# A change to a kernel

A Trainium2 kernel in raw Bass. Each change is traced through the code before it is run; then its result is given, and at the end why.

## The inputs

From the reference program:

~~~python
D_MODEL = 1024
BATCH = 1
SEQ = 128
DEPTH = 2
DEC_BATCH = 1
DEC_SEQ = 512
PAST_LEN = 256
GRID_W = 64
HEAD_DIM = 64
MIX_W = D_MODEL
H_A = 6
A_W = H_A * HEAD_DIM
H_B = 6
KV_B = 2
B_W = H_B * HEAD_DIM
H_C = 4
DIFF_HD = 32
C_W = H_C * 2 * DIFF_HD
CONV_W = 3
CHUNK = 64
Q_BLOCK = 128
ROPE_THETA = 10000.0
D_FF = 2816
N_EXP = 8
TOP_K = 2
D_FF_E = 1408
N_DENSE = (DEPTH + 1) // 2
N_MOE = DEPTH // 2
EPS = 1e-6
SPLIT_SIZES = (3 * A_W, A_W, 2 * H_A, 2 * H_A, B_W, KV_B * HEAD_DIM, KV_B * HEAD_DIM, C_W, C_W, C_W)
IN_COLS = 3 * A_W + A_W + 4 * H_A + B_W + 2 * KV_B * HEAD_DIM + 3 * C_W
kernel_name = 'hymba_deltanet_gqa_diff_dit_step'
~~~

The reference program's inputs, by name, type and shape:

~~~text
x_prompt: float32 [1, 128, 1024]
x_sample: float32 [1, 512, 1024]
state_delta: float32 [1, 2, 2, 6, 64, 64]
cache_gqa_k: float32 [1, 2, 256, 2, 64]
cache_gqa_v: float32 [1, 2, 256, 2, 64]
cache_diff_k: float32 [1, 2, 256, 4, 2, 32]
cache_diff_v: float32 [1, 2, 256, 4, 64]
c: float32 [1, 1024]
c_ctx: float32 [1024]
ada_w: float32 [2, 1024, 6144]
ada_b: float32 [2, 6144]
norm_mix: float32 [2, 1024]
norm_ffn: float32 [2, 1024]
w_in: float32 [2, 1024, 2968]
conv_w: float32 [2, 3, 1152]
dn_a_log: float32 [2, 2, 6]
dn_dt_bias: float32 [2, 2, 6]
dn_norm: float32 [2, 64]
gqa_q_norm: float32 [2, 64]
gqa_k_norm: float32 [2, 64]
diff_lambda: float32 [2, 4, 32]
diff_norm: float32 [2, 64]
w_out: float32 [2, 1024, 1024]
ffn_w_gu: float32 [1, 1024, 5632]
ffn_w_down: float32 [1, 2816, 1024]
moe_router: float32 [1, 1024, 8]
moe_w_gu: float32 [1, 8, 1024, 2816]
moe_w_down: float32 [1, 8, 1408, 1024]
final_norm: float32 [1024]
~~~

## The kernel

This version passes the check below. Parts that the changes do not touch are left out, as marked.

~~~python
import math
from contextlib import ExitStack, contextmanager
import numpy as np
import concourse.bass as bass
from concourse import mybir
F32 = mybir.dt.float32
I32 = mybir.dt.int32
U32 = mybir.dt.uint32
F32R = mybir.dt.float32r
ACT = mybir.ActivationFunctionType
ALU = mybir.AluOpType
AX = mybir.AxisListType
P = 128
D = 1024
KC = D // P
T = 640
NT = T // P
DEPTH = 2
HD = 64
HA = 6
# ... lines 21 to 33 left out
NE = 8
# ... lines 35 to 45 left out
class Chain:
    def __init__(self, eng, sem):
        self.eng, self.sem, self.n = eng, sem, 0
    def __call__(self, ins, wait=True):
        self.n += 1
        ins.then_inc(self.sem, 1)
        if wait:
            self.eng.wait_ge(self.sem, self.n)
@contextmanager
def stage(nc, names):
# ... lines 56 to 59 left out
    nc.clear_and_free_semaphores(list(sems.values()))
# ... lines 61 to 63 left out
def bcast_last(ap, n):
    return ap.unsqueeze(2).to_broadcast([ap.shape[0], ap.shape[1], n])
class Split:
    def __init__(self, k, scope, name, width, raw_slots, slots, tiles, sources, used=lambda n: ("w_used", n + 1),
# ... lines 68 to 78 left out
        count = [0] * raw_slots
# ... lines 80 to 100 left out
    def split_hi(self, act, s, n):
# ... lines 102 to 104 left out
        if n >= self.slots:
            sem, value = self.used(n - self.slots)
            act.wait_ge(s[sem], value)
        act.copy(self.hi[:, n % self.slots, 0:w], self.raw[:, q, 0:w]).then_inc(s["w_hi"], 1)
# ... lines 109 to 113 left out
class Kernel:
# ... lines 115 to 118 left out
        self.ps = ctx.enter_context(nc.psum_tensor("ps", [P, 8, 512], F32))
# ... lines 120 to 134 left out
    def prologue(self):
        nc, i, ps = self.nc, self.i, self.ps
# ... lines 137 to 140 left out
        with ExitStack() as scope:
# ... lines 142 to 146 left out
            modr = sb("mod_row", [P, 2, 512])
            cond = sb("cond_wide", [P, KC, 32])
# ... lines 149 to 153 left out
            with stage(nc, names) as (block, s):
# ... lines 155 to 181 left out
                def _(pool):
                    pool.memset(cond[:], 0.0).then_inc(s["cleared"], 1)
                @block.tensor
                def _(pe):
# ... lines 186 to 200 left out
                    pe.wait_ge(s["cond"], 1)
                    for q in range(NQ + 1):
                        if q < NQ:
                            if q >= 2:
                                pe.wait_ge(s["mod_row"], q - 1)
# ... lines 206 to 217 left out
                        if q:
                            pe.wait_ge(s["mod_row"], q)
# ... lines 220 to 226 left out
                def _(act):
                    act.wait_ge(s["cols_out"], 2)
                    act.wait_ge(s["cleared"], 1)
                    act.activation(cond[:, :, 0:2].rearrange("p k s -> p s k"),
                                   self.cols[:, 96:112].rearrange("p (s k) -> p s k", s=2),
                                   ACT.Silu).then_inc(s["cond"], 1)
# ... lines 233 to 237 left out
                    for q in range(NQ):
# ... lines 239 to 241 left out
                        act.copy(modr[:, q % 2, :], ps[:, q % 2, :]).then_inc(s["mod_row"], 1)
                @block.vector
                def _(dve):
# ... lines 245 to 260 left out
                    for q in range(NQ):
                        dve.wait_ge(s["mod_col"], q + 1)
                        dve.tensor_tensor(self.mod[:].rearrange("p l m k s -> p (l m k) s")[:, 16 * q:16 * q + 16, :]
# ... lines 264 to 266 left out
                                          .to_broadcast([P, 4, 4, 2]), ALU.add).then_inc(s["mod_sum"], 1)
# ... lines 268 to 275 left out
    def norm_programs(self, s, u, small, diag, mul, add, h=None, parts=None):
        ps, xT, sums = self.ps, self.xT, self.sums
# ... lines 278 to 280 left out
        def act_rest(act):
            for k in range(KC):
                act.wait_ge(s["scaled"], k + 1)
# ... lines 284 to 286 left out
                if parts:
                    act.wait_ge(s["moved"], 2 * k + 2)
                    act.copy(parts[0][:, k], u[:, k]).then_inc(s["n_hi"], 1)
# ... lines 290 to 292 left out
                dve.tensor_copy(small, sums[0]).then_inc(s["both"], 1)
                dve.wait_ge(s["both"], 1)
                dve.tensor_tensor(small, small, sums[1], ALU.add).then_inc(s["both"], 1)
# ... lines 296 to 303 left out
        def dve_rest(dve):
            dve.wait_ge(s["spread"], 1)
            halves = ps[:, 6:8, 0:T // 2]
            for k in range(KC + 1):
                if k < KC:
                    dve.tensor_tensor(u[:, k].rearrange("p (b n) -> p b n", b=2), xT[:, k].rearrange("p (b n) -> p b n", b=2), halves,
                                      ALU.mult).then_inc(s["scaled"], 1)
# ... lines 311 to 321 left out
        nc, i, ps = self.nc, self.i, self.ps
# ... lines 323 to 350 left out
    def in_proj(self, l, hhi, hlo):
        nc, i, ps, tm = self.nc, self.i, self.ps, self.tm
# ... lines 353 to 364 left out
        with ExitStack() as scope:
# ... lines 366 to 394 left out
            with stage(nc, names) as (block, s):
# ... lines 396 to 457 left out
                def _(pe):
# ... lines 459 to 471 left out
                    pe.wait_ge(s["scaled"], KC)
# ... lines 473 to 530 left out
                def _(act):
# ... lines 532 to 538 left out
                    for c in range(9):
# ... lines 540 to 543 left out
                        act.copy(pad[:, c + 1, at[1]:at[1] + T // 2 - P], ps[:, 2 * (c % 4), P:T // 2]).then_inc(s["fm_act"], 1)
                        if c:
                            silu(c - 1)
                    for q in range(20):
# ... lines 548 to 573 left out
                        if n < 3:
                            act.copy(tm[:, t, n * TMT:(n + 1) * TMT], ps[:, t, 0:TMT]).then_inc(s["tm_out"], 1)
# ... lines 576 to 585 left out
                def _(dve):
# ... lines 587 to 616 left out
                    qkv, bg, eg, glp = self.qkv, self.bg, self.eg, self.glp
# ... lines 618 to 667 left out
                    dve.tensor_tensor(eg[:, 1], eg[:, 1], bg[:, 0], ALU.mult).then_inc(s["half"], 1)
                    for j in range(2):
                        q = slice(64 * j, 64 * j + 64)
                        for a in range(2):
                            for half in range(2):
                                d = half ^ a
                                dve.tensor_copy(glp[q, a, :, 3 * d:3 * d + 3],
                                                eg[q, 2 + a, half].rearrange("p m (i j) -> p m i j", j=2)[:, :, :, j]
# ... lines 676 to 690 left out
    def delta_scan(self, l):
        nc, i, ps, qkv, bg = self.nc, self.i, self.ps, self.qkv, self.bg
        kqT, eg, glp, oA = self.kqT, self.eg, self.glp, self.oA
        W = HA * HD
        half_of = (slice(0, 64), slice(64, 128))
# ... lines 696 to 698 left out
        NU = len(units)
        SL = 3
        with ExitStack() as scope:
            def sb(name, shape, dt=F32):
                return scope.enter_context(nc.sbuf_tensor(f"{name}_{l}", shape, dt))
            MT = sb("MT", [P, NT, 2, HA, HD])
            AT = sb("AT", [P, NT, 2, HA, HD])
            XT = sb("XT", [P, 2, 2, HA, HD])
            F = sb("X_diag", [P, 2, 2, HA, HD])
            TF = sb("X_turned", [P, 2, HA, HD])
            Y = sb("Y", [P, 2, HA, HD])
            DT = sb("M_level", [P, 2, HA, HD])
            early = sb("G_decay", [P, 2 * D])
            G = early[:, 0:2 * W].rearrange("p (a h n) -> p a h n", a=2, h=HA)
# ... lines 713 to 719 stand in the diff
            z = sb("z", [P, 2, HA, HD])
            tq = self.rest[:, 1536:2304].rearrange("p (a h n) -> p a h n", a=2, h=HA)
            ob = sb("o_second", [P, NT, HA, HD])
            room = oA[:].rearrange("p t n -> p (t n)")
            tab = room[:, D:D + 512].rearrange("p (u n) -> p u n", u=2)
            cond = room[:, D + 512:D + 512 + 2 * KC + 32]
            prod = room[:, D + 560:D + 560 + 56 * 3]
            late = AT[:, 0:2].rearrange("p m a h n -> p (m a h n)")
            row = MT[:, 0].rearrange("p a h n -> p (a h n)")[:, 0:256]
            md, fd = self.diag_in, self.diag_out
            def ring(n):
                return early[:, n % SL * D:n % SL * D + D] if n % SL < 2 else room[:, 0:D] if n < 4 * KC else late[:, 0:D]
            def ox(q, t, a):
                return qkv[q, t, 0:HA, :] if a == 0 else ob[q, t]
            def tile(m, a, half):
                return m if a == half or m == 0 else NT - m
# ... lines 736 to 740 left out
            def pairs(ap):
                return ap.rearrange("p (i j) n -> p i j n", j=2)
            def v3(ap):
                return ap.rearrange("p (h d) -> p h d", d=HD)
            def head(ap, h, n=HD):
                return ap[:, h * n:(h + 1) * n]
# ... lines 747 to 759 stand in the diff
                def _(sp):
                    sp.dma_start(tab[0:96], i["sub_tab"].rearrange("a n -> (a n)").partition_broadcast(96)).then_inc(s["tab_in"], 16)
                    for j in range(2):
                        sp.dma_start(S[64 * j:64 * j + 64, 1], i["state_delta"][0, l].rearrange(
                            "d (h j) k v -> j k d h v", j=2)[j]).then_inc(s["s_in"], 16)
                    def bring_out(n):
                        for a in range(2):
                            sp.wait_ge(s["turned"], 2 * n + a + 1)
                            sp.wait_ge(s["mt"], 2 * n + a + 1)
                            sp.dma_start(rows(md, n, a, 1, a), qkv[half_of[a], n, 0:HA, :]).then_inc(s["m_out"], 16)
                            sp.dma_start(rows(md, n, a, 1, 1 - a), MT[half_of[1 - a], n, a]).then_inc(s["m_out"], 16)
# ... lines 771 to 776 left out
                    def bring_blocks(p):
# ... lines 778 to 780 left out
                        for half in range(2):
                            sp.dma_start(F[half_of[half], p % 2].rearrange("p a h n -> p (a h) n"), rows(fd, p, 0, 2, half)
# ... lines 783 to 791 left out
                    for p in range(2, NT):
                        bring_blocks(p)
                        if p == 2:
                            sp.wait_ge(s["s_new"], 2)
                            for j in range(2):
                                sp.dma_start(self.o["state"][0, l].rearrange("d (h j) k v -> j k d h v", j=2)[j],
                                             S[64 * j:64 * j + 64, 0]).then_inc(s["s_out"], 16)
                    sp.wait_ge(s["s_out"], 32)
                @block.gpsimd
                def _(pool):
                    together = Chain(pool, s["o_pool"])
                    def log_decay(n, a):
                        if n:
                            pool.wait_ge(s["dec"], 2 * n + a - 1)
                        pool.tensor_tensor(G[:, a], bcast_mid(self.comp(K_U + a), HA), bcast_last(bg[:, 1, a, n, :], HD), ALU.mult
                                           ).then_inc(s["g"], 1)
                    def mask(n, a):
                        pool.wait_ge(s["at"], 2 * n + a + 1)
                        pool.tensor_tensor(AT[:, n, a], AT[:, n, a], bcast_mid(self.comp(K_U + a), HA), ALU.mult
                                           ).then_inc(s["atm"], 1)
                    def level(m, a, lev, sem):
                        pool.tensor_tensor(DT[:, a], MT[:, m, a], bcast_mid(self.comp(K_LV + 2 * lev + a), HA), ALU.mult
                                           ).then_inc(s[sem], 1)
                    def keys(sc, a):
                        if sc:
                            pool.wait_ge(s["upd"], 2 * (sc - 1) + a + 1)
                        for half, q in enumerate(half_of):
                            pool.tensor_tensor(kd[q, a], qkv[q, tile(sc, a, half), HA:2 * HA, :], bcast_last(eg[q, 1, a, sc, :], HD),
                                               ALU.mult).then_inc(s["kd"], 1)
                            pool.wait_ge(s["kd"], 4 * sc + 2 * a + half + 1)
                    def total(t, half):
                        d0, d1 = (ox(half_of[half], t, half), ox(half_of[half], NT - t, 1 - half))
                        together(pool.tensor_tensor(v3(oA[half_of[half], t, 0:AW]), d0, d1, ALU.add))
                    log_decay(0, 0)
                    log_decay(0, 1)
                    pool.memset(cond[:, 2 * KC:], 0.0).then_inc(s["cleared"], 1)
                    for n in range(NT):
                        if n + 1 < NT:
                            log_decay(n + 1, 0)
# ... lines 831 to 837 stand in the diff
                        pool.wait_ge(s["mt"], a + 1)
                        level(0, a, 0, "dt4")
                    keys(0, 0)
                    keys(0, 1)
                    for p in range(NT + 1):
                        sc = p - 1
                        lev, scan = p < NT, sc >= 0
# ... lines 845 to 848 left out
                        if scan and sc + 1 < NT:
# ... lines 850 to 854 left out
                        if scan and sc + 1 < NT:
                            keys(sc + 1, 1)
                        if sc == 3:
                            pool.wait_ge(s["ada_mm"], 4 * KC)
                            pool.wait_ge(s["sub"], 30)
                            pool.wait_ge(s["o_sum"], 8)
                            together(pool.tensor_tensor(v3(oA[:, 0, 0:AW]), ox(slice(0, P), 0, 0), ox(slice(0, P), 0, 1), ALU.add))
# ... lines 862 to 864 left out
                        if sc == 4:
                            pool.wait_ge(s["ada_mm"], NU * KC)
                            pool.wait_ge(s["o_sum"], 9)
# ... lines 868 to 870 left out
                def _(pe):
                    quads = ((0, 0), (1, 1), (0, 1), (1, 0))
                    def decay(n, a):
# ... lines 874 to 877 left out
                        for q in half_of:
                            mm = pe.matmul(decays[a][q], self.comp(K_SL + a)[q], flat(G[q, a]), start=True, stop=True)
                        mm.then_inc(s["dec"], 1)
                    def kk(n, a):
                        u = 2 * n + a
                        if u >= 2:
                            pe.wait_ge(s["at"], u - 1)
                        for i_ in range(3):
                            for j, half in quads:
                                q, t, at = half_of[j], tile(n, a, half), half_of[half]
# ... lines 888 to 911 stand in the diff
                        pe.wait_ge(s["xt"], 2 * u + 2)
                        for h in range(HA):
                            for q in half_of:
                                mm = pe.matmul(head(solved[q], h), XT[q, sc % 2, a, h], t1[q, a, h], start=True, stop=True)
                        mm.then_inc(s["xt1"], 1)
                    def grow(sc, a):
                        u = 2 * sc + a
                        pe.wait_ge(s["z"], u + 1)
                        pe.wait_ge(s["kd"], 2 * u + 2)
                        if u:
                            pe.wait_ge(s["s_new"], u)
                        for i_ in range(3):
                            for half, j in quads:
                                q, h = half_of[half], 2 * i_ + j
                                mm = pe.matmul(head(grown[half_of[j], half ^ a], i_), kd[q, a, h], z[q, a, h],
                                               start=True, stop=True)
                        mm.then_inc(s["upd"], 1)
                    def attend(sc, a):
                        u = 2 * sc + a
                        pe.wait_ge(s["tq"], u + 1)
# ... lines 932 to 938 stand in the diff
                            for half, q in enumerate(half_of):
                                mm = pe.matmul(head(levels[a][q], h), DT[q, a, h], first(F[:, p % 2], TF, a, half)[:, h], start=True, stop=True)
                        mm.then_inc(s[sem], 1)
                    def modulate(u, k):
                        if u >= NU:
                            return
                        n = KC * u + k
                        if n == 0:
                            pe.wait_ge(s["cond"], 1)
                            pe.wait_ge(s["cleared"], 1)
                        if k == 0 and u >= 2:
                            pe.wait_ge(s["mod_row"], u - 1)
                        pe.wait_ge(s[f"ada_in{n % SL}"], 16 * (n // SL + 1))
                        for g in range(4):
                            mm = pe.matmul(modp[u % 2][32 * g:32 * g + 32], cond[:, 2 * k:2 * k + 32], ring(n)[:, g * 256:(g + 1) * 256],
                                           start=(k == 0), stop=(k == KC - 1))
                        mm.then_inc(s["ada_mm"], 1)
                    def turn_row(u):
                        if not 0 <= u < NU:
                            return
                        pe.wait_ge(s["mod_row"], u + 1)
                        if u:
                            pe.wait_ge(s["mod_sum"], u)
                        two = self.ident.rearrange("p (g r) -> p g r", g=4)[:, :, 0:2]
                        for c in range(2):
                            mm = pe.matmul(modt[:, 8 * c:8 * c + 8], row[:, c * P:(c + 1) * P], two, start=True, stop=True)
# ... lines 965 to 971 left out
                    for p in range(NT + 1):
                        sc = p - 1
                        lev, scan = p < NT, sc >= 0
                        if scan:
# ... lines 976 to 986 left out
                        if scan:
                            solve(sc, 0)
                        modulate(p, 2)
                        if lev:
                            for a in range(2):
                                pe.wait_ge(s["y4c"], 2 * p + a + 1)
                                for h in range(HA):
                                    for half, q in enumerate(half_of):
# ... lines 995 to 999 left out
                        if scan:
# ... lines 1001 to 1007 left out
                        if scan:
# ... lines 1009 to 1011 left out
                        if lev:
                            for a in range(2):
                                pe.wait_ge(s["y5c"], 2 * p + a + 1)
                                for h in range(HA):
                                    for half, q in enumerate(half_of):
                                        mm = pe.matmul(head(levels[a][q], h), Y[q, a, h], first(TF, F[:, p % 2], a, half)[:, h],
# ... lines 1018 to 1020 left out
                        if scan:
                            solve(sc, 1)
                        modulate(p, 7)
                        if scan:
# ... lines 1025 to 1027 left out
                        turn_row(NT)
                @block.scalar
                def _(act):
                    def values(sc, a):
                        if sc:
# ... lines 1033 to 1041 stand in the diff
                    def bring(n):
                        u, k = divmod(n, KC)
                        if u >= NU:
                            return
                        lay, m = units[u]
                        if n >= SL:
                            act.wait_ge(s["ada_mm"], n - SL + 1)
                        if n % SL == 2 and n >= 4 * KC:
                            act.wait_ge(s["av"], 4)
                        act.dma_start(ring(n), i["ada_w"][lay, k * P:(k + 1) * P, m * D:(m + 1) * D]
                                      ).then_inc(s[f"ada_in{n % SL}"], 16)
                    act.activation(cond[:, 0:2 * KC].rearrange("p (k s) -> p s k", s=2),
                                   self.cols[:, 96:112].rearrange("p (s k) -> p s k", s=2), ACT.Silu).then_inc(s["cond"], 1)
                    for n in range(NT):
                        for a in range(2):
                            u = 2 * n + a
                            act.wait_ge(s["dec"], u + 1)
                            if u >= 2:
# ... lines 1060 to 1068 stand in the diff
                    act.wait_ge(s["dec"], 2 * NT)
                    for n in range(SL):
                        bring(n)
                    for p in range(NT + 1):
                        sc = p - 1
                        lev, scan = p < NT, sc >= 0
                        if lev:
                            for a in range(2):
                                act.wait_ge(s["y4"], 2 * p + a + 1)
                                act.copy(flat(Y[:, a]), levels[a]).then_inc(s["y4c"], 1)
                        bring(KC * p + 3)
                        bring(KC * p + 4)
# ... lines 1081 to 1089 stand in the diff
                            for a in range(2):
                                act.wait_ge(s["y5"], 2 * p + a + 1)
                                act.copy(flat(Y[:, a]), levels[a]).then_inc(s["y5c"], 1)
                        if scan and sc + 1 < NT:
                            values(sc + 1, 0)
                        bring(KC * p + 8)
# ... lines 1096 to 1107 stand in the diff
                                act.wait_ge(s["mod_col"], p)
                            else:
                                act.wait_ge(s["dt5"], 2)
                            act.copy(row, modp[p % 2]).then_inc(s["mod_row"], 1)
                        bring(KC * p + 10)
                @block.vector
                def _(dve):
                    product = Chain(dve, s["prod"])
                    def form_pair(n, a):
                        u = 2 * n + a
                        dve.wait_ge(s["dexp"], u + 1)
                        dve.tensor_tensor(DD[:, a], DD[:, a], bcast_last(bg[:, 0, a, n, :], HD), ALU.mult).then_inc(s["ddb"], 1)
# ... lines 1120 to 1122 left out
                        dve.tensor_tensor(pairs(MT[:, n, a]), kq[:, 0], pairs(DD[:, a]), ALU.mult).then_inc(s["mt"], 1)
                        dve.tensor_tensor(pairs(AT[:, n, a]), kq[:, 1], pairs(DD[:, a]), ALU.mult).then_inc(s["at"], 1)
                        dve.wait_ge(s["mt"], u + 1)
                        q = half_of[a]
# ... lines 1127 to 1137 left out
                    def substitute(b, k):
# ... lines 1139 to 1141 left out
                        part_k = prod[0:96, 0:(n1 - n0) * (15 - k) * k].rearrange("p (m r c) -> p m r c", m=n1 - n0, c=k)
                        product(dve.tensor_tensor(part_k, w[:, :, k + 1:16, k:k + 1].to_broadcast(size),
                                                  w[:, :, k:k + 1, 0:k].to_broadcast(size), ALU.mult))
                        dve.tensor_tensor(w[:, :, k + 1:16, 0:k], w[:, :, k + 1:16, 0:k], part_k, ALU.add).then_inc(s["sub"], 1)
                        dve.wait_ge(s["sub"], 15 * b + k + 1)
# ... lines 1147 to 1168 stand in the diff
                        u, st = 2 * sc + a, 1 if sc else 0
                        dve.wait_ge(s["upd"], u + 1)
                        dve.wait_ge(s["sdec"], u + 1)
                        w = S[:, st].rearrange("p d i v -> p d (i v)")
                        dve.tensor_tensor(w, w, grown, ALU.add).then_inc(s["s_new"], 1)
                    def answer(sc, a):
# ... lines 1175 to 1181 stand in the diff
                        lay, m = units[u]
                        dve.wait_ge(s["mod_col"], u + 1)
                        dve.tensor_tensor(self.mod[:, lay, m].rearrange("p (g c) s -> p g c s", g=4),
                                          modt.rearrange("p (c g s) -> p g c s", c=2, g=4),
                                          self.cols[:, 48 * lay + 8 * m:][:, 0:8].rearrange("p (g c) -> p g c", g=4).unsqueeze(3)
                                          .to_broadcast([P, 4, 2, 2]), ALU.add).then_inc(s["mod_sum"], 1)
# ... lines 1188 to 1199 left out
                    for p in range(NT + 1):
                        sc = p - 1
                        lev, scan = p < NT, sc >= 0
# ... lines 1203 to 1208 left out
                        if scan:
# ... lines 1210 to 1214 left out
                        if lev:
                            for a in range(2):
                                u = 2 * p + a
                                dve.wait_ge(s["p4"], u + 1)
                                dve.tensor_tensor(flat(F[:, p % 2, a]), flat(F[:, p % 2, a]), levels[a], ALU.subtract).then_inc(s["sub4"], 1)
# ... lines 1220 to 1233 left out
                        if lev:
                            for a in range(2):
                                u = 2 * p + a
                                dve.wait_ge(s["p5"], u + 1)
                                if p >= 2:
                                    dve.wait_ge(s["xt1"], u - 3)
# ... lines 1240 to 1249 left out
                    dve.wait_ge(s["o_sum"], 10)
                    for t, half in ((1, 0), (4, 1)):
                        q = half_of[half]
                        dve.tensor_tensor(v3(oA[q, t, 0:AW]), ox(q, t, half), ox(q, NT - t, 1 - half), ALU.add
                                          ).then_inc(s["o_dve"], 1)
    def attention(self, l):
        nc, i, ps, tm, mixed, oC = self.nc, self.i, self.ps, self.tm, self.mixed, self.oC
# ... lines 1257 to 1260 left out
        with ExitStack() as scope:
# ... lines 1262 to 1273 left out
            with ExitStack() as inner:
# ... lines 1275 to 1303 left out
                with stage(nc, names) as (block, s):
# ... lines 1305 to 1371 left out
                    def _(act):
# ... lines 1373 to 1389 left out
                        def bring_out(n):
# ... lines 1391 to 1397 left out
                            act.copy(kBlo[:, k0:k0 + P], bank[2][:, 0]).then_inc(s["out_b"], 1)
                            act.wait_ge(s["turned_c"], n + 1)
                            act.copy(kC[0:RC, 0:4, k0:k0 + P], bank[5][0:RC]).then_inc(s["out_ck"], 1)
# ... lines 1401 to 1430 left out
            NU, NKL = len(units), (PAST + 4 * P) // P
# ... lines 1432 to 1473 left out
            def ring(v, item):
                n = len(IN_RING) * v + IN_RING.index(item)
                return ps[:, RING + n % NRING, :]
# ... lines 1477 to 1514 left out
            def values(u, k):
                kind, h = units[u]
                c0 = VB0 + h // 3 * HD if kind == "B" else VC0 + h * HD
                if 1 <= k <= 2:
                    c0 -= VB0 if kind == "B" else VC0
                    return (cvB if kind == "B" else cvC)[:, k - 1, c0:c0 + HD]
                return tm[:, k - 2 if k else 0, c0:c0 + HD]
            with stage(nc, "scores least p_in inv2_in joined turned copied_act copied_dve pv o_sb o_turned o_out chain zeroed filled root inv gated"
# ... lines 1523 to 1560 left out
                def _(pe):
                    def scores(u, j):
# ... lines 1563 to 1567 left out
                        for t in tiles_of((m, t_)):
                            k0, k1 = (0, P) if t == 0 else (P, KEYS)
                            qs = slice(t * P, (t + 1) * P)
# ... lines 1571 to 1666 left out
                def _(dve):
# ... lines 1668 to 1681 left out
                    def out(u):
# ... lines 1683 to 1689 left out
                        dve.tensor_tensor(dst, po, bcast_last(w, HD), ALU.mult).then_inc(s["o_out"], 1)
# ... lines 1691 to 1730 left out
                def _(act):
# ... lines 1732 to 1749 left out
                    def bring(u, j):
# ... lines 1751 to 1753 left out
                        act.copy(place(u, j), turned(u, j)).then_inc(s["copied_act"], 1)
                    def bring_out(u):
# ... lines 1756 to 1758 left out
                        act.copy(oT[:], ps[:, OB, 0:3 * P]).then_inc(s["o_sb"], 1)
# ... lines 1760 to 1794 left out
    def out_proj(self, l):
        nc, ps, mixed, oC = self.nc, self.ps, self.mixed, self.oC
        with ExitStack() as scope:
# ... lines 1798 to 1809 left out
            with stage(nc, "chain ms root copied o_sq o_gain o_done turned hi lo added sq acc summed ahead " + ws.names) as (block, s):
# ... lines 1811 to 1825 left out
                def _(dve):
# ... lines 1827 to 1842 left out
                    dve.tensor_tensor(mc, oC, dr[:].unsqueeze(3).to_broadcast([P, NT, HC, HD]), ALU.mult).then_inc(s["o_done"], 1)
# ... lines 1844 to 1851 left out
                def _(act):
                    def upper(n):
                        t, g = n % NT, n // NT
                        act.wait_ge(s["turned"], n + 1)
                        act.copy(self.mhi[:, 4 * g:4 * g + 4, t * P:(t + 1) * P], block_of(n)).then_inc(s["hi"], 1)
# ... lines 1857 to 1923 left out
    def reserve(self, width):
        self.ahead = ExitStack()
        return self.ahead.enter_context(self.nc.sbuf_tensor(f"w_ahead_{self.nc.next_id()}", [P, 2, width], F32, side="right"))
    def square_programs(self, s, acc, sqr, first):
        ps = self.ps
# ... lines 1929 to 1951 left out
        for a, b, half, j in PIECES:
# ... lines 1953 to 1964 left out
    def experts(self, l, pos, w):
        nc, i, ps, xT = self.nc, self.i, self.ps, self.xT
# ... lines 1967 to 1971 left out
        NU, PW, SMALL = 6, 2048, 64
# ... lines 1973 to 1993 left out
        with ExitStack() as scope:
# ... lines 1995 to 2025 left out
            key0, key, wide, high = (sb(n, [P, NE]) for n in ("key_first", "key", "wide_block", "high_block"))
# ... lines 2027 to 2045 left out
            def count(name, r, off=0, ahead=0):
# ... lines 2047 to 2123 left out
            def wait_used(eng, r, n):
                if n < 0:
# ... lines 2126 to 2128 left out
                    if kind == "d":
                        eng.wait_ge(s["dn"], count("units", r, u + 1 - NU))
                    else:
                        eng.wait_ge(s["gu"], count("tiles", r))
# ... lines 2133 to 2136 left out
                else:
                    eng.wait_ge(s["dn"], count("units", r, u + 1))
            def wait_raw_free(eng, r, n):
                if is_first(r) and n < 0:
                    return
                eng.wait_ge(s["w_hi"], count("pieces", r, n + 1))
                eng.wait_ge(s["w_lo"], count("pieces", r, n + 1))
                if isinstance(r, int) and size(r - 1 if n < 0 else r) == 192:
# ... lines 2145 to 2147 left out
                    else:
                        eng.wait_ge(s["dn"], count("units", r - 1 if n < 0 else r, u + 1))
            with stage(nc, names) as (block, s):
# ... lines 2151 to 2156 left out
                def _(sp):
# ... lines 2158 to 2184 left out
                    def feed(r):
                        sp.wait_ge(s["h_turned"], count("groups", r, 0, 1))
# ... lines 2187 to 2200 left out
                def _(pe):
# ... lines 2202 to 2236 left out
                    mm.then_inc(s["count"], 1)
# ... lines 2238 to 2257 left out
                    def multiply(r, u, tile):
# ... lines 2259 to 2261 left out
                        if u == 0:
                            pe.wait_ge(s["h_lo"], count("groups", r, 0, 1) if last else count("groups", r, 2))
# ... lines 2264 to 2279 left out
                        for k in range(KC):
                            if k == 0 or k == 4 and u < NU - 1:
                                pe.wait_ge(s["w_lo"], count("pieces", r, at("g", u, k // 4) + 1))
# ... lines 2283 to 2302 left out
                    def down(r, u, tile):
                        c = size(r)
                        pe.wait_ge(s["a_lo"], unit_done(r, u))
                        pe.wait_ge(s["w_lo"], count("pieces", r, at("d", u) + 1))
                        if u == 0 and not is_first(r):
                            pe.wait_ge(s["y_act"], count("rounds", r))
                            pe.wait_ge(s["y_dve"], count("rounds", r))
                        for b in range(blocks_of(u)):
                            st, sp_ = u == 0 and b == 0, u == NU - 1 and b == blocks_of(u) - 1
# ... lines 2312 to 2325 left out
                    def work(r):
# ... lines 2327 to 2329 left out
                        for u in range(NU):
# ... lines 2331 to 2339 left out
                            if u == NU - 3:
                                pe.wait_ge(s["blk_in"], count("blocks", r, PER["blocks"][next_size(r)], 1))
                                turn_group(coming[0])
                            if u == NU - 1:
                                for n, g in enumerate(coming[1:]):
                                    if n == 2:
                                        pe.wait_ge(s["h_lo"], count("groups", r, 1, 1))
# ... lines 2347 to 2356 left out
                def _(act):
                    act_root(act)
                    for k in ACT_CHUNKS:
                        act.wait_ge(s["scaled"], k + 1)
# ... lines 2361 to 2363 left out
                    for n in range(2 * NT):
# ... lines 2365 to 2369 left out
                        act.copy(htok[:, t, 512 * g:512 * g + 512], ps[:, TURN[n % 4], :]).then_inc(s["h_tok"], 1)
# ... lines 2371 to 2374 left out
                    def split(r, n, ahead=0):
# ... lines 2376 to 2378 left out
                        act.copy(part(whi, n), raw_piece(n)).then_inc(s["w_hi"], 1)
# ... lines 2380 to 2384 left out
                    def take(r, u, tile):
# ... lines 2386 to 2389 left out
                        if not (is_first(r) and u < 2):
                            act.wait_ge(s["dn"], count("units", r, u - 1))
                        act.copy(act_place(ahi, u, tile), act_turned(c, u, tile)).then_inc(s["a_hi"], 1)
                    def upper(r, c, m, ahead):
# ... lines 2394 to 2396 left out
                        act.wait_ge(s["h_turned"], count("groups", r, m + 1, ahead))
                        act.copy(group_place(hhi, g), turned_group(g)).then_inc(s["h_hi"], 1)
# ... lines 2399 to 2402 left out
                    def work(r):
# ... lines 2404 to 2427 left out
                        act.wait_ge(s["dn"], count("units", r, NU))
                        if not is_first(r):
                            act.wait_ge(s["y_free"], count("rounds", r))
# ... lines 2431 to 2441 left out
                def _(dve):
# ... lines 2443 to 2453 left out
                    for k in range(KC):
                        dve.tensor_tensor(u_[:, k].rearrange("p (b n) -> p b n", b=2), xT[:, k].rearrange("p (b n) -> p b n", b=2),
                                          ps[:, 6:8, 0:T // 2], ALU.mult).then_inc(s["scaled"], 1)
# ... lines 2457 to 2471 left out
                    dve.wait_ge(s["count"], 1)
# ... lines 2473 to 2628 left out
        nc, i, ps = self.nc, self.i, self.ps
# ... lines 2630 to 2736 left out
        nc, i, ps = self.nc, self.i, self.ps
# ... lines 2738 to 2860 left out
def shape_constants():
# ... lines 2862 to 2864 left out
    half, j, i_ = r // 64, r % 64, c % 64
# ... lines 2866 to 2872 left out
    row, col = (pos // 64).astype(np.float32), (pos % 64).astype(np.float32)
# ... lines 2874 to 2910 left out
~~~

## The check

Each version is built for the chip and then run in the instruction-level simulator with its race detector on. The run must end, and the outputs must be finite and agree with the reference within bounds. A version can fail by a data race, a semaphore race, a deadlock, NaN or inf, wrong values, a read of memory that it has not written, or a refusal by the build. The simulator fills memory that was never written with NaN and refuses most reads of bytes that still belong to an earlier tile.

## Change 1, to the kernel above

~~~diff
--- before.py
+++ after.py
@@ -713,7 +713,6 @@
             DD = early[:, 2 * W:4 * W].rearrange("p (a h n) -> p a h n", a=2, h=HA)
             inv = sb("sub_inv", [P, NT, 16, 16])
             S = sb("S", [P, 2, 2, 3, HD])
-            SB = self.rest[:, 0:1536].rearrange("p (s d i n) -> p s d i n", s=2, d=2, i=3)
             kd = sb("kd", [P, 2, HA, HD])
             vc = sb("v_both", [P, 2, HA, HD])
             t1 = sb("t1", [P, 2, HA, HD])
@@ -747,13 +746,16 @@
             forming = [ps[:, b:b + 2, 0:3 * P] for b in (0, 6)]
             decays = [ps[:, b, 0:W] for b in (2, 5)]
             levels = [ps[:, 3 + a, 0:W] for a in range(2)]
-            asked, solved, grown = ps[:, 5, 0:W], ps[:, 6, 0:W], ps[:, 6:8, 0:3 * HD]
+            read_k, read_q = (ps[:, 5:7, o:o + 3 * HD].rearrange("p j (i n) -> p i j n", n=HD) for o in (0, 3 * HD))
+            solved, grown = ps[:, 7, 0:W], ps[:, 6:8, 0:3 * HD]
             modp, modt = [ps[:, b, 0:256] for b in range(2)], ps[:, 2, 0:16]
             def first(x, y, a, half):
                 return (x if a == half else y)[half_of[half], a]
+            def by_pairs(ap):
+                return ap.rearrange("p (i j) -> p i j", j=2).unsqueeze(3).to_broadcast([P, 3, 2, HD])
             names = ("s_zero s_in s_out tab_in g dec dexp ddb kk mt at atm turned m_out c_in w_init sub prod "
                      "f_out f_in0 f_in1 t4 dt4 y4 y4c p4 sub4 t5 dt5 y5 y5c p5 xt "
-                     "v_both ks scaled t1 xt1 z qs tq sdec kd upd s_new wide av o_sum o_pool o_dve "
+                     "v_both ks scaled t1 xt1 z qs tq sdec kd upd s_new av o_sum o_pool o_dve "
                      "cleared cond ada_mm mod_row mod_col mod_sum mod_out " + " ".join(f"ada_in{q}" for q in range(SL)))
             with stage(nc, names) as (block, s):
                 @block.sync
@@ -831,7 +833,6 @@
                             log_decay(n + 1, 1)
                         if n == 0:
                             pool.memset(S[:, 0], 0.0).then_inc(s["s_zero"], 1)
-                            pool.memset(self.rest[:, 0:1536], 0.0).then_inc(s["s_zero"], 1)
                         mask(n, 0)
                         mask(n, 1)
                     for a in range(2):
@@ -888,24 +889,25 @@
                                 mm = pe.matmul(head(forming[a][at, j], i_, P), kqT[q, t, i_, 0, at], kqT[q, t, i_, :, at],
                                                start=True, stop=True)
                         mm.then_inc(s["kk"], 1)
-                    def read_state(sc, a, j, to, sem):
+                    def read_state(sc, a, w, to, sem):
                         for i_ in range(3):
-                            for half, q in enumerate(half_of):
-                                mm = pe.matmul(to[q, i_ * P:(i_ + 1) * P], kqT[:, tile(sc, a, half), i_, j, q],
-                                               SB[:, 1 if sc else 0, half ^ a, i_], start=True, stop=True)
+                            for j, half in quads:
+                                r, q = half_of[j], half_of[half]
+                                mm = pe.matmul(to[q, i_, j], kqT[r, tile(sc, a, half), i_, w, q], S[r, 1 if sc else 0, half ^ a, i_],
+                                               start=True, stop=True)
                         mm.then_inc(s[sem], 1)
                     def ask(sc, a):
                         u = 2 * sc + a
                         if u == 0:
-                            pe.wait_ge(s["s_zero"], 2)
+                            pe.wait_ge(s["s_zero"], 1)
                         else:
-                            pe.wait_ge(s["wide"], max(4, 2 * u))
-                            pe.wait_ge(s["z"], u)
                             pe.wait_ge(s["s_new"], u)
-                        read_state(sc, a, 0, solved, "ks")
+                        if u == 2:
+                            pe.wait_ge(s["s_in"], 32)
+                        read_state(sc, a, 0, read_k, "ks")
                         if u:
                             pe.wait_ge(s["o_sum"], u)
-                        read_state(sc, a, 1, asked, "qs")
+                        read_state(sc, a, 1, read_q, "qs")
                     def solve(sc, a):
                         u = 2 * sc + a
                         pe.wait_ge(s["t1"], u + 1)
@@ -932,7 +934,7 @@
                         pe.wait_ge(s["atm"], u + 1)
                         for h in range(HA):
                             for q in half_of:
-                                mm = pe.matmul(head(asked[q], h), AT[q, sc, a, h], z[q, a, h], start=True, stop=True)
+                                mm = pe.matmul(read_q[q, h // 2, h % 2], AT[q, sc, a, h], z[q, a, h], start=True, stop=True)
                         mm.then_inc(s["av"], 1)
                     def cross(p, a, sem):
                         for h in range(HA):
@@ -1033,9 +1035,6 @@
                             act.wait_ge(s["t1"], 2 * (sc - 1) + a + 1)
                         for half, q in enumerate(half_of):
                             act.copy(vc[q, a], qkv[q, tile(sc, a, half), 2 * HA:3 * HA, :]).then_inc(s["v_both"], 1)
-                    def widen(count, st):
-                        for j, q in enumerate(half_of):
-                            act.copy(SB[q, st, :, :, HD * j:HD * j + HD], S[q, st]).then_inc(s["wide"], 1)
                     def bring_z(sc, a):
                         act.wait_ge(s["xt1"], 2 * sc + a + 1)
                         act.copy(z[:, a], v3(solved)).then_inc(s["z"], 1)
@@ -1060,9 +1059,6 @@
                                 act.wait_ge(s["at"], u - 1)
                             act.activation(flat(DD[:, a]), decays[a], ACT.Exp).then_inc(s["dexp"], 1)
                         if n == 2:
-                            act.wait_ge(s["s_zero"], 2)
-                            act.wait_ge(s["s_in"], 32)
-                            widen(0, 1)
                             values(0, 0)
                             values(0, 1)
                     act.wait_ge(s["at"], 2 * NT)
@@ -1081,9 +1077,6 @@
                         if scan:
                             bring_z(sc, 0)
                         bring(KC * p + 5)
-                        if scan:
-                            act.wait_ge(s["s_new"], 2 * sc + 1)
-                            widen(sc, 1 if sc else 0)
                         bring(KC * p + 6)
                         bring(KC * p + 7)
                         if lev:
@@ -1096,12 +1089,8 @@
                         if scan:
                             bring_z(sc, 1)
                         bring(KC * p + 9)
-                        if scan:
-                            if sc:
-                                act.wait_ge(s["s_new"], 2 * sc + 2)
-                                widen(sc, 1)
-                            if sc + 1 < NT:
-                                values(sc + 1, 1)
+                        if scan and sc + 1 < NT:
+                            values(sc + 1, 1)
                         if p < NU:
                             act.wait_ge(s["ada_mm"], KC * (p + 1))
                             if p:
@@ -1147,22 +1136,20 @@
                     def ask(sc, a):
                         u = 2 * sc + a
                         dve.wait_ge(s["ks"], u + 1)
-                        dve.tensor_tensor(t1[:, a], v3(solved), bcast_last(eg[:, 0, a, sc, :], HD), ALU.mult).then_inc(s["scaled"], 1)
+                        dve.tensor_tensor(pairs(t1[:, a]), read_k, by_pairs(eg[:, 0, a, sc, :]), ALU.mult).then_inc(s["scaled"], 1)
                         dve.wait_ge(s["v_both"], 2 * u + 2)
                         dve.wait_ge(s["scaled"], u + 1)
                         dve.tensor_tensor(t1[:, a], vc[:, a], t1[:, a], ALU.subtract).then_inc(s["t1"], 1)
                     def keep(sc, a):
                         u, st = 2 * sc + a, 1 if sc else 0
                         dve.wait_ge(s["qs"], u + 1)
-                        dve.tensor_tensor(tq[:, a], v3(asked), bcast_last(eg[:, 0, a, sc, :], HD), ALU.mult).then_inc(s["tq"], 1)
+                        dve.tensor_tensor(pairs(tq[:, a]), read_q, by_pairs(eg[:, 0, a, sc, :]), ALU.mult).then_inc(s["tq"], 1)
                         if u == 2:
                             dve.wait_ge(s["s_in"], 32)
                         elif u:
                             dve.wait_ge(s["s_new"], u)
                         else:
-                            dve.wait_ge(s["s_zero"], 2)
-                        if u:
-                            dve.wait_ge(s["wide"], max(4, 2 * u))
+                            dve.wait_ge(s["s_zero"], 1)
                         dve.tensor_tensor(S[:, st].rearrange("p d i v -> p (d i) v"), S[:, st].rearrange("p d i v -> p (d i) v"),
                                           bcast_last(glp[:, a, sc], HD), ALU.mult).then_inc(s["sdec"], 1)
                     def gather(sc, a):
@@ -1175,7 +1162,7 @@
                         u = 2 * sc + a
                         dve.wait_ge(s["av"], u + 1)
                         dve.wait_ge(s["tq"], u + 1)
-                        dve.tensor_tensor(ox(slice(0, P), sc, a), v3(asked), tq[:, a], ALU.add).then_inc(s["o_sum"], 1)
+                        dve.tensor_tensor(pairs(ox(slice(0, P), sc, a)), read_q, pairs(tq[:, a]), ALU.add).then_inc(s["o_sum"], 1)
                     def column(u):
                         if not 0 <= u < NU:
                             return
~~~

### Trace

1. The hunks, in order.
- 713: the SBUF view `SB` is removed.
- 747: `asked` goes. `read_k` and `read_q` become views of PSUM banks 5:7 at columns 0:192 and 192:384, as `p i j n`, so j picks the bank. `solved` moves from bank 6 to bank 7. `grown` stays in banks 6:8, columns 0:192. `by_pairs` is added and the semaphore `wide` is dropped.
- 831: the second memset on `s_zero` is removed.
- 888: `read_state` uses K=64 matmuls over `quads` and reads `S` directly. `ask` loses the waits on `wide` and `z`, waits `s_zero` 1, and waits `s_in` 32 at u == 2.
- 932: `attend` writes `read_q[q, h // 2, h % 2]`.
- 1033 to 1096: `widen`, its calls and their waits (`s_zero`, `s_in`, `s_new`) leave ScalarE.
- 1147 to 1175: VectorE `ask`, `keep` and `answer` read `read_k` and `read_q`. `keep` waits `s_zero` 1 and loses `wide`.

2. Shapes and operands. `to[q, i_, j]` is [64, 64] fp32 in PSUM. The stationary `kqT[r, tile, i_, w, q]` is [64, 64] and `S[r, st, d, i_]` is [64, 64], both starting on the partitions of r. Each VectorE instruction has one PSUM input of shape [P, 3, 2, 64], matched by `pairs(...)` and `by_pairs`. All operands are legal.

3. Values. `SB` held `S[q, st]` in column block j for partition half j and zeros elsewhere. The old K=128 product therefore gave head 2i+j from rows r = half j only. The new matmul computes the same product into bank 5+j, slot i. `pairs` uses h = 2i+j and `attend` uses `h // 2, h % 2`, so the head mapping agrees.

4. Row tiles within `read_state`. The Trainium skill, "PSUM — Partial Sum Buffer", states that different row tiles cannot write one bank at once, and that the collision unit measured is bank × quadrant. Row tile j writes only bank 5+j, so the call is clean in itself. In `attend` the row tile q writes only partitions q, which are disjoint quadrants.

5. Semaphore counts. `s_zero` now has one increment, and both remaining waits ask for 1. `s_in` gets two DMAs of 16, and both waits ask for the full 32. No semaphore name `wide` remains in the printed lines.

6. Writers of `S` before the PE reads it. At u=0 it is the memset, covered by `s_zero` 1. At u=1 it is `gather` 0, covered by `s_new` 1. At u=2 `S[:, 1]` comes from the DMA, covered by the new `s_in` 32. At u=9 `s_new` 9 covers it. Can `keep`'s in-place decay of `S[:, st]` overtake the PE read? It follows `dve.wait_ge(s["qs"], u + 1)`. `qs` sits on the last matmul of `ask`, and the Trainium skill, "TensorE: Matmul & The Clock Gate", says matmuls complete in program order. That wait closes it.

7. The removed `pe.wait_ge(s["z"], u)`. `ask` no longer writes `solved`. `solve(u)` overwrites bank 7 after `grow(u-1)`, which waited `z` u. `grow(u)` writes bank 7 after `z` u+1. `solve(u)` is also behind `s_new` u from `ask(u)`, so `gather(u-1)` has finished reading `grown`. Bank 7 is covered.

8. `read_k` write against earlier readers. The previous `read_k` read leads through `scaled`, `t1`, `xt1`, `z` and `upd` to `s_new` u, so it is complete. The `read_k` matmuls of step u write banks 5 and 6 after `s_new` u only; the wait `o_sum` u comes after them. `answer(u-1)` reads `read_q` in the same banks and the same quadrants, at other columns. In the passing code this write went to bank 6, while `asked` lay in bank 5. Whether the new pair is ordered depends on whether `answer` precedes `gather` on VectorE, and those call sites are left out (lines 1203 to 1249).

9. `read_k` read against the `read_q` write of the same step. At u=0 the PE runs `read_state(sc, a, 0, read_k, "ks")`. `if u:` skips the wait, and `read_state(sc, a, 1, read_q, "qs")` issues 12 matmuls into banks 5 and 6, columns 192:384, on all four quadrants. VectorE runs `dve.wait_ge(s["ks"], u + 1)` and then reads `read_k`: banks 5 and 6, columns 0:192, all 128 partitions. Is there any edge between that read and those writes? The read waits only on `ks` 1, which fires before the `read_q` matmuls. The PE waits on neither `scaled` nor `t1` before them. At u=4 and u=9 the only wait is `o_sum` u, which belongs to step u-1 and says nothing about step u's read. In the passing code the two sides were bank 6 (`solved`) and bank 5 (`asked`). The PSUM page cited in step 4 says a TensorE write and a VectorE read in one bank × quadrant collide even at disjoint columns. The pair is unordered on every trip, starting at u=0, so this is a PSUM bank conflict.

10. `grow` against `read_q`. `grow(u)` writes bank 6, columns 0:192, after `z` u+1 and `kd`. `keep(u)` reads `read_q` in bank 6 and increments `tq`, and `grow` has no wait on `tq`. If `grow` is issued before `attend`, only VectorE's program order could link them. In the same way, `gather(u)` reads bank 6 while `attend(u)` writes bank 6 at columns 192:384. These bytes are disjoint, the bank is shared, and the deciding call order is left out. They remain possible further conflicts.

11. Byte-level overlap. `grown` and `read_k` share bank 6, columns 0:192. `grow(u)` is behind `z` u+1, which descends from the `read_k` read through `scaled`. `ask(u+1)` is behind `s_new` u+1. Every `start=True` group in banks 5 to 7 is a single matmul, so cleared written-bits harm nothing there. No shared byte is left unordered here.

12. Removed ScalarE waits. `s_zero`, `s_in` and `s_new` guarded `widen`. `values` reads `qkv` and keeps its own `t1` wait. SP stores `S[:, 0]` after `s_new` 2, and no later step writes `S[:, 0]`. In the printed lines nothing else leaned on those waits.

13. Weighing. Shapes, values, counts and byte-level orderings hold, so no refusal, deadlock, NaN or wrong value follows from the printed lines. The fault of step 9 is structural and is present at the first scan step on every schedule. Steps 8 and 10 rank below it as possible repeats. The version would pass only if bank sharing at disjoint columns went unreported. The forecast is a PSUM bank conflict in banks 5 and 6 between the `read_q` matmuls and VectorE's read of `read_k`.

Verdict before the run: it fails with a data race (chance of passing: 27 in 100).

### Result

The version failed with a data race.

~~~text
PsumBankConflict: PSUM bank conflict (core 0): DVE READ(ps) and the earlier PE WRITE(ps) both use PSUM bank 5, partitions 0-31, and nothing orders them: the earlier instruction is PE instruction #1373 and engine DVE is only synchronized with PE instructions through #1364.
Prior Instruction I-2651 :  PE Matmult out=[dt.float32@ps_set+2880:[[4096, 64], [1, 64]]] in=[dt.float32@S_0_set+128:[[768, 64], [1, 64]], dt.float32@conv_in_out_0_set+640:[[6440, 64], [1, 64]]] start_tensor_calc=True stop_tensor_calc=True tile_size=(64, 64) tile_position=(0, 0) 
Current Instruction I-4449 : DVE TensorTensor wait:S[ks_2075]>=1 out=[dt.float32@t1_0_set:[[768, 128], [1, 384]]] in=[dt.float32@ps_set+2560:[[4096, 128], [64, 3], [512, 2], [1, 64]], dt.float32@conv_in_out_0_set+6168:[[6440, 128], [1, 6], [0, 64]]] op=AluOpType.mult  update:S[scaled_2075]++1
~~~

## Trying a fix

Step 9 found it: in bank 5, DVE `I-4449` reads `read_k` after `ks` 1, beside PE `I-2651` (#1373, past #1364) of `read_q`. Banks must differ: `read_k` takes 6:8, `solved` 6, `read_q` 5, which also clears steps 8 and 10; bank 5's row tiles then need a semaphore.

~~~diff
--- before.py
+++ after.py
@@ -747,6 +747,7 @@
             decays = [ps[:, b, 0:W] for b in (2, 5)]
             levels = [ps[:, 3 + a, 0:W] for a in range(2)]
-            read_k, read_q = (ps[:, 5:7, o:o + 3 * HD].rearrange("p j (i n) -> p i j n", n=HD) for o in (0, 3 * HD))
-            solved, grown = ps[:, 7, 0:W], ps[:, 6:8, 0:3 * HD]
+            read_k = ps[:, 6:8, 0:3 * HD].rearrange("p j (i n) -> p i j n", n=HD)
+            read_q = ps[:, 5, 0:W].rearrange("p (i j n) -> p i j n", j=2, n=HD)
+            solved, grown = ps[:, 6, 0:W], ps[:, 6:8, 0:3 * HD]
             modp, modt = [ps[:, b, 0:256] for b in range(2)], ps[:, 2, 0:16]
             def first(x, y, a, half):
@@ -756,5 +757,5 @@
             names = ("s_zero s_in s_out tab_in g dec dexp ddb kk mt at atm turned m_out c_in w_init sub prod "
                      "f_out f_in0 f_in1 t4 dt4 y4 y4c p4 sub4 t5 dt5 y5 y5c p5 xt "
-                     "v_both ks scaled t1 xt1 z qs tq sdec kd upd s_new av o_sum o_pool o_dve "
+                     "v_both ks scaled t1 xt1 z q_low qs tq sdec kd upd s_new av o_sum o_pool o_dve "
                      "cleared cond ada_mm mod_row mod_col mod_sum mod_out " + " ".join(f"ada_in{q}" for q in range(SL)))
             with stage(nc, names) as (block, s):
@@ -891,6 +892,9 @@
                         mm.then_inc(s["kk"], 1)
                     def read_state(sc, a, w, to, sem):
-                        for i_ in range(3):
-                            for j, half in quads:
+                        for j in range(2):
+                            if w and j:
+                                mm.then_inc(s["q_low"], 1)
+                                pe.wait_ge(s["q_low"], 2 * sc + a + 1)
+                            for i_, half in ((i_, half) for i_ in range(3) for half in range(2)):
                                 r, q = half_of[j], half_of[half]
                                 mm = pe.matmul(to[q, i_, j], kqT[r, tile(sc, a, half), i_, w, q], S[r, 1 if sc else 0, half ^ a, i_],
~~~

VectorE's `read_k` read now lies in banks 6 and 7 while `read_q` is written in bank 5, the bank split between queries and state updates of the passing kernel. `s_new` orders the earlier `grown` read before `read_k`, and `t1` orders `solve` behind its read. `q_low` separates the two row tiles of bank 5 and takes the slot of the dropped `wide`. The new risks are that self-wait and left-out lines near the formation phase; both look small. Chance of passing: 83 in 100.

The patched version passed the check.

The run confirms that the split, with `q_low`, passes; the patched version was not run on a chip. It cures the fault: the pair shares no bank. "Banks must differ" is too strong, since a PE wait on `scaled` before `read_q` would also order the reported pair. Given up is the interleaving of row tiles over `quads`, in `read_k` too. No run tested `q_low` alone, and the printed lines show no second place to mend.

## Why change 1 failed

The rule comes from the Trainium skill, "PSUM — Partial Sum Buffer": two engines that access one bank × quadrant at the same time collide whatever the columns. A chip would raise `PSUM_COLLISION` and likely read wrong data when the two overlap (not run). The first kernel was safe because `solved` lay in bank 6 and `asked` in bank 5.

The trace in hindsight. Step 9 decided it and named the reported pair at u = 0. Its "unordered on every trip" and its "says nothing about step u's read" go beyond the printed lines: the run shows u = 0 only, and for later u the pair depends on whether `answer(u-1)`, which raises `o_sum`, stands before or after `ask(u)` on VectorE, an order that is left out. Step 7 holds without call order: `solve(u)` waits `t1` u + 1, which descends through `ks`, `s_new` u and `upd` u from `grow(u-1)`. Steps 8 and 10 rested on left-out call order and said so. The run of change 1 stopped at the first conflict, so they stay unsettled for the failing version. The patched version does not have those pairs: `read_q` in bank 5 shares no bank with `read_k` or `grown` in banks 6 and 7.

To carry over. When a change packs two matmul outputs into different columns of one PSUM bank, list each VectorE or ScalarE access of that bank and check that it is ordered against every PE write to the same bank × quadrant, whichever of the two comes first; a semaphore on the first output's last matmul does not order the second output's matmuls issued after it.
